# A change to a kernel

A Trainium2 kernel in raw Bass. Each change is traced through the code before it is run; then its result is given, and at the end why.

## The inputs

From the reference program:

~~~python
D_MODEL = 1024
BATCH = 1
SEQ = 1024
DEPTH = 1
DEC_BATCH = 8
DEC_SEQ = 1
PAST_LEN = 256
PAGE_SIZE = 128
SSM_INNER = 2 * D_MODEL
SSM_HEAD_DIM = 64
SSM_HEADS = SSM_INNER // SSM_HEAD_DIM
SSM_GROUPS = 4
SSM_STATE = 128
SSM_CONV = 4
SSM_CHUNK = 128
SSM_GN = SSM_GROUPS * SSM_STATE
SSM_CONV_DIM = SSM_INNER + 2 * SSM_GN
ATTN_HEAD_DIM = 64
ATTN_HEADS = D_MODEL // ATTN_HEAD_DIM
ATTN_KV_HEADS = 4
ATTN_WIDTH = ATTN_HEADS * ATTN_HEAD_DIM
IDX_HEADS = 4
IDX_DIM = 64
IDX_WEIGHT_SCALE = IDX_HEADS ** -0.5 * IDX_DIM ** -0.5
TOPK_MAX = 256
Q_BLOCK = 128
ROPE_THETA = 10000.0
FFN_HIDDEN = ((8 * D_MODEL + 3 * 256 - 1) // (3 * 256)) * 256
NORM_EPS = 1e-6
IN_SPLITS = (SSM_INNER, SSM_INNER, SSM_GN, SSM_GN, SSM_HEADS,
             ATTN_WIDTH, ATTN_KV_HEADS * ATTN_HEAD_DIM, ATTN_KV_HEADS * ATTN_HEAD_DIM,
             IDX_HEADS * IDX_DIM, IDX_DIM, IDX_HEADS, D_MODEL, D_MODEL)
IN_DIM = sum(IN_SPLITS)
kernel_name = 'ssd_dsa_gated_hybrid_step'
~~~

The reference program's inputs, by name, type and shape:

~~~text
x_prompt: float32 [1, 1024, 1024]
x_sample: float32 [8, 1, 1024]
cache_k: float32 [1, 20, 128, 4, 64]
cache_v: float32 [1, 20, 128, 4, 64]
cache_kidx: float32 [1, 20, 128, 64]
state_conv: float32 [1, 8, 3, 3072]
state_ssm: float32 [1, 8, 32, 64, 128]
page_table: int32 [8, 2]
c_prompt: float32 [1, 1024]
c_sample: float32 [8, 1024]
w_ada: float32 [1, 1024, 6144]
b_ada: float32 [1, 6144]
norm1_g: float32 [1, 1024]
w_in: float32 [1, 1024, 9060]
conv_w: float32 [1, 4, 3072]
conv_b: float32 [1, 3072]
dt_bias: float32 [1, 32]
a_log: float32 [1, 32]
d_skip: float32 [1, 32]
ssm_norm_g: float32 [1, 2048]
w_proj_ssm: float32 [1, 2048, 1024]
w_proj_attn: float32 [1, 1024, 1024]
w_out: float32 [1, 1024, 1024]
norm2_g: float32 [1, 1024]
w_ffn_in: float32 [1, 1024, 5632]
w_ffn_out: float32 [1, 2816, 1024]
final_g: float32 [1024]
~~~

## The kernel

This version passes the check below. Parts that the changes do not touch are left out, as marked.

~~~python
from contextlib import ExitStack
import concourse.bass as bass
from concourse import mybir
F32 = mybir.dt.float32
F32R = mybir.dt.float32r
I32 = mybir.dt.int32
BF16 = mybir.dt.bfloat16
ALU = mybir.AluOpType
ACT = mybir.ActivationFunctionType
AX = mybir.AxisListType
P = 128
D = 1024
SEQ, DEC = 1024, 8
NT = SEQ + DEC
TT = SEQ // P
KB = D // P
TC, CW = 3, NT // 3
EPS = 1e-6
INNER, HEADS, HD, GROUPS, NST, CONV = 2048, 32, 64, 4, 128, 4
# ... lines 20 to 25 left out
NPAGE = PAST // PAGE
SKEYS = PAST + 1
TOPK = min(256, SEQ // 4)
# ... lines 29 to 35 left out
FAR = -3.0e38
OFF = -1.0e30
# ... lines 38 to 44 left out
def weight_slabs(A):
# ... lines 46 to 48 left out
    def k8(at, n=256):
        return lambda s: s.rearrange("p (k n) -> p k n", k=KB)[:, :, at:at + n]
# ... lines 51 to 77 left out
def ring_load(K, eng, stage, used):
    first, last = K.span[stage]
    for n in range(first + RING, min(last + RING, len(K.slabs))):
        eng.wait_ge(*used(n - RING - first))
        for place, src in K.slabs[n]:
            eng.dma_start(place(K.ring[:, n % RING, :]), src).then_inc(K.landed[n % RING], 16)
def slab_of(K, n, k=KB):
    return K.ring[:, n % RING, :].rearrange("p (k n) -> p k n", k=k)
def modulation(K):
    nc, A, ps = K.nc, K.A, K.ps
    first, last = K.span["ada"]
    with ExitStack() as ctx:
        def sb(name, shape):
            return ctx.enter_context(nc.sbuf_tensor(name, shape, F32))
        c_rows = sb("c_rows", [9, D])
        c_silu = sb("c_silu", [9, D])
        cT = K.cT
        mod = sb("mod", [9, 2 * D])
        vec_rows = sb("vec_rows", [P, 2, P])
        c_in, vec_in, mod_b = K.sem("c_in"), K.sem("vec_in"), K.sem("mod_bias_in")
        silu_done, cT_ps, cT_done = K.sem("c_silu_done"), K.sem("cT_in_psum"), K.sem("cT_done")
# ... lines 99 to 105 stand in the diff
            sp.dma_start(c_rows[0:1, :], A["c_prompt"]).then_inc(c_in, 16)
            sp.dma_start(c_rows[1:9, :], A["c_sample"]).then_inc(c_in, 16)
            sp.dma_start(K.ident[:], A["k_ident"]).then_inc(K.ident_in, 16)
            for n in range(RING):
                for place, src in K.slabs[n]:
                    sp.dma_start(place(K.ring[:, n, :]), src).then_inc(K.landed[n], 16)
            sp.dma_start(mod[:, :], A["b_ada"][0, 0:2 * D].partition_broadcast(9)).then_inc(mod_b, 16)
            rows = ((0, 0, A["conv_w"][0].rearrange("i (b p) -> (i b) p", p=P), 96),
# ... lines 114 to 117 left out
            for part, r0, src, n in rows:
                sp.dma_start(vec_rows[r0:r0 + n, part, :], src).then_inc(vec_in, 16)
            for dst, name in ((K.le, "k_le"), (K.gt, "k_gt"), (K.ones, "k_ones"), (K.diag_off, "k_diag_off")):
# ... lines 121 to 130 left out
        def _(pe):
            pe.wait_ge(K.ident_in, 16)
            pe.wait_ge(silu_done, 1)
            for k in range(KB):
                mm = nc.tensor.transpose(ps[:, 7, 9 * k:9 * k + 9], c_silu[:, P * k:P * k + P], K.ident[0:9, 0:9])
            mm.then_inc(cT_ps, 1)
            pe.wait_ge(cT_done, 1)
            for n in range(first, last):
                i = n - first
                pe.wait_ge(*ring_landed(K, n))
# ... lines 141 to 147 stand in the diff
            nc.tensor.transpose(ps[:, 4, 0:120], vec_rows[0:120, 0, :], K.ident[0:120, 0:120])
            nc.tensor.transpose(ps[:, 4, 120:152], vec_rows[0:32, 1, :], K.ident[0:32, 0:32]).then_inc(vec_ps, 1)
            pe.wait_ge(summed, last - first)
            for a, part in enumerate((0, 1)):
                for k in range(KB):
                    mm = nc.tensor.transpose(ps[:, 5, (8 * a + k) * 9:(8 * a + k) * 9 + 9],
                                             mod[:, D * part + P * k:D * part + P * k + P], K.ident[0:9, 0:9])
            mm.then_inc(modT_ps, 1)
# ... lines 156 to 162 stand in the diff
                nc.vector.tensor_tensor(mod[:, 256 * i:256 * i + 256], ps[0:9, i % 2, 0:256],
                                        mod[:, 256 * i:256 * i + 256], ALU.add).then_inc(summed, 1)
            dve.wait_ge(vec_ps, 1)
            nc.vector.tensor_copy(K.vecs[:], ps[:, 4, 0:152]).then_inc(step, 1)
            dve.wait_ge(modT_ps, 1)
            nc.vector.tensor_copy(K.modT[:, 0:2].rearrange("p a k s -> p (a k s)"), ps[:, 5, 0:144]).then_inc(step, 1)
            dve.wait_ge(step, 2)
            sc = K.modT[:, 1, :, :]
            nc.vector.tensor_scalar(sc, sc, 1.0, None, ALU.add).then_inc(step, 1)
            dve.wait_ge(step, 3)
            g = K.vecs[:, 120:128].unsqueeze(2).to_broadcast([P, KB, 9])
            nc.vector.tensor_tensor(sc, sc, g, ALU.mult)
def norm_stage(K, tag, which, hT, source):
    nc, ps = K.nc, K.ps
    with ExitStack() as ctx:
        def sb(name, shape):
            return ctx.enter_context(nc.sbuf_tensor(tag + name, shape, F32))
        x = sb("x", [P, 3, D])
        xn = sb("xn", [P, 2, D])
        sq = sb("sq", [P, D])
# ... lines 183 to 187 left out
        block = ctx.enter_context(nc.Block())
# ... lines 189 to 196 left out
        def _(act):
            def square(t):
# ... lines 199 to 202 left out
                nc.scalar.activation(sq[0:r, :], x[0:r, t % 3, :], ACT.Square,
                                     accum_out=stat[0:r, 0, t:t + 1]).then_inc(squared, 1)
                act.wait_ge(mean, t + 1)
                nc.scalar.activation(stat[0:r, 2, t:t + 1], stat[0:r, 1, t:t + 1], ACT.Sqrt).then_inc(root, 1)
            def move(t):
                for h in range(2):
                    act.wait_ge(turned, 2 * t + h + 1)
                    for j in range(4):
                        k = 4 * h + j
                        mv = nc.scalar.activation(hT[:, k, P * t:P * t + P], ps[:, 2 * (t % 2) + h, P * j:P * j + P],
                                                  ACT.Identity, bias=K.modT[:, 2 * which, k, 0:1],
# ... lines 214 to 257 left out
def project(K, hT, T):
    nc, A, ps = K.nc, K.A, K.ps
# ... lines 260 to 262 left out
    with ExitStack() as ctx:
        def sb(name, shape):
            return ctx.enter_context(nc.sbuf_tensor(name, shape, F32))
# ... lines 266 to 312 left out
        def _(act):
            def rows(s):
                for t in range(9):
# ... lines 316 to 320 left out
                    nc.scalar.copy(dst, ps[0:r, (9 * s + t) % 4, 0:n]).then_inc(out_of_ps, 1)
# ... lines 322 to 381 left out
        def _(pe):
            def gemm_slab(s):
                n = first + s
                w = slab_of(K, n)
# ... lines 386 to 395 left out
            def turn_slab(s):
                for u in range(units_before[s], units_before[s + 1]):
# ... lines 398 to 400 left out
                    for j in range(4):
                        t = 4 * h + j
                        pe.wait_ge(rotated, roped_before[s] + t + 1)
                        mm = nc.tensor.transpose(ps[0:w, 4 + u % 3, P * j:P * j + P], src(t), K.ident[:])
                    mm.then_inc(turned, 1)
            gemm_slab(0)
            w = slab_of(K, first)
            for k in range(KB):
                mm = nc.tensor.matmul(ps[0:HEADS, 7, 0:DEC], w[:, k, 0:HEADS], hT[:, k, SEQ:NT],
# ... lines 410 to 415 left out
BIAS_AT = [P * i * (i + 1) // 2 for i in range(TT + 1)]
def select(K, hT, T):
    nc, A, ps = K.nc, K.A, K.ps
    first, last = K.span["gates"]
    with ExitStack() as ctx:
# ... lines 421 to 437 stand in the diff
        fill = []
# ... lines 439 to 445 stand in the diff
            order += [("index", IH * (i - 2) + h) for h in range(IH)]
# ... lines 447 to 452 stand in the diff
        @block.sync
        def _(sp):
            def used(i):
# ... lines 456 to 460 left out
        def _(pool):
            v, n = nc.gpsimd, [0]
            def link(ins):
                n[0] += 1
                ins.then_inc(score_step, 1)
# ... lines 466 to 474 stand in the diff
                    to = term[:, 0:L] if h else sc
                    v.tensor_tensor(to, relu[:, h, 0:L], w, ALU.mult).then_inc(relu_used, 1)
                    pool.wait_ge(relu_used, IH * (i - 2) + h + 1)
                    if h:
                        link(v.tensor_tensor(sc, sc, term[:, 0:L], ALU.add))
                v.tensor_tensor(sc[:, L - P:L], sc[:, L - P:L], K.diag_off[:], ALU.add).then_inc(score_done, 1)
        @block.tensor
        def _(pe):
            for kind, u in order:
                if kind == "index":
# ... lines 485 to 487 left out
                    rows = slice(HD * (h % 2), HD * (h % 2) + HD)
                    for c0 in range(0, P * (i + 1), 512):
                        n = min(512, P * (i + 1) - c0)
                        mm = nc.tensor.matmul(ps[:, 4 + 2 * (u % 2) + c0 // 512, 0:n],
                                              T.qiT[rows, h // 2, P * i:P * i + P], T.kiT[rows, c0:c0 + n],
                                              start=True, stop=True)
                    mm.then_inc(idx_ps, 1)
                else:
                    j = place[kind, u]
                    if j >= 4:
                        pe.wait_ge(*emptied(j - 4))
                    if kind == "mod":
# ... lines 500 to 507 stand in the diff
                        f, c = u // TC, u % TC
                        if u % (2 * TC) == 0:
                            pe.wait_ge(*ring_landed(K, first + 24 + f // 2))
                        w = slab_of(K, first + 24 + f // 2)
# ... lines 512 to 519 left out
                    w = slab_of(K, first + 3 * n)
# ... lines 521 to 525 left out
        def _(act):
            for kind, u in order:
                if kind == "index":
                    i, h = units[u]
                    L = P * (i + 1)
# ... lines 531 to 533 left out
                    nc.scalar.activation(relu[:, h, 0:L], ps[:, 4 + 2 * (u % 2):6 + 2 * (u % 2), :]
                                         .rearrange("p a n -> p (a n)")[:, 0:L], ACT.Relu).then_inc(relu_done, 1)
                elif kind == "xbc":
# ... lines 537 to 539 left out
                    nc.scalar.copy(xbc[:, u % 2, :], ps[:, place[kind, u] % 4, 0:CW]).then_inc(xbc_kept, 1)
                    act.wait_ge(xbc_kept, u + 1)
                    c = u % TC
                    act.dma_start(A["s_xbc"][u // TC, :, CW * c:CW * c + CW], xbc[:, u % 2, :]).then_inc(xbc_out[u % 2], 16)
                elif kind == "mod":
# ... lines 545 to 551 stand in the diff
                    n, fb, c = groups[u]
                    b = 2 * n + fb
                    act.wait_ge(gemm, u + 1)
                    if c == 0 and b >= 2:
                        act.wait_ge(sig_out[b % 2], 16 * (b // 2))
                    nc.scalar.activation(sig[:, b % 2, CW * c:CW * c + CW], ps[:, place[kind, u] % 4, 0:CW],
# ... lines 558 to 566 left out
        def _(dve):
            n = [0]
            def link(ins):
                n[0] += 1
                ins.then_inc(step, 1)
                dve.wait_ge(step, n[0])
            v = nc.vector
# ... lines 574 to 599 stand in the diff
        def sb(name, shape):
            return ctx.enter_context(nc.sbuf_tensor(name, shape, F32))
        prob = sb("prob", [P, 2, SEQ])
        probT = sb("probT", [P, 2, SEQ])
        y = sb("y", [P, 2, D])
        k_hi, k_lo = (ctx.enter_context(nc.sbuf_tensor(n, [P, KVH, SEQ], F32R)) for n in ("k_hi", "k_lo"))
        q_both = ctx.enter_context(nc.sbuf_tensor("q_both", [P, 2, AH // 2, P], F32R))
# ... lines 607 to 612 left out
        block = ctx.enter_context(nc.Block())
# ... lines 614 to 616 left out
        def chunks(i):
            L = P * (i + 1)
            if L <= 512:
                return 0, [(0, L)]
            at = P if L < 7 * P else 0
            return at, [(0, 512 - at), (512 - at, L)]
        @block.gpsimd
        def _(pool):
            half = AH // 2
            for i in range(TT):
                cols = slice(P * i, P * i + P)
# ... lines 628 to 633 left out
                for g in range(2):
# ... lines 635 to 639 left out
                    for odd in range(2):
                        own, other = slice(HD * odd, HD * odd + HD), slice(HD * (1 - odd), HD * (1 - odd) + HD)
# ... lines 642 to 644 left out
                        nc.gpsimd.tensor_copy(out[own, odd], q[own]).then_inc(q_rounded, 1)
                        pool.wait_ge(q_rounded, n + 1)
                        nc.gpsimd.tensor_tensor(out[other, odd], q[own], out[own, odd].bitcast(F32),
# ... lines 648 to 658 left out
        for e, (kind, q, _) in enumerate(events):
            seen[kind, q] = e
        def bank_free(eng, e):
            if e >= 3:
                kind, q, _ = events[e - 3]
                eng.wait_ge(t_moved if kind == "prob" else y_moved, q + 1)
        @block.tensor
        def _(pe):
            def qk_unit(n):
# ... lines 668 to 673 left out
                at, parts = chunks(i)
# ... lines 675 to 724 left out
        def _(dve):
            def logit(n):
                i = tile(n)
                L = P * (i + 1)
# ... lines 729 to 731 left out
                nc.vector.tensor_tensor_reduce(
                    out=prob[:, n % 2, 0:L], in0=ps[:, 2 * (n % 2):2 * (n % 2) + 2, :].rearrange("p a n -> p (a n)")[:, chunks(i)[0]:chunks(i)[0] + L],
                    in1=T.bias[:, BIAS_AT[i]:BIAS_AT[i] + L], scale=1.0, scalar=FAR, op0=ALU.add, op1=ALU.max,
                    accum_out=top[:, n % 2:n % 2 + 1]).then_inc(logits, 1)
# ... lines 736 to 754 left out
        def _(act):
            e = 0
            def move(upto):
                nonlocal e
                while e < upto:
                    kind, q, n = events[e]
                    if kind == "prob":
# ... lines 762 to 767 left out
                        nc.scalar.copy(probT[:, n % 2, P * b0:P * b0 + w], ps[:, 4 + e % 3, 0:w]).then_inc(t_moved, 1)
# ... lines 769 to 774 left out
            def exp(n):
                L = P * (tile(n) + 1)
# ... lines 777 to 779 left out
                nc.scalar.activation(prob[:, n % 2, 0:L], prob[:, n % 2, 0:L], ACT.Exp, bias=nbias[:, n % 2:n % 2 + 1],
                                     scale=ATT_SCALE, accum_out=total[:, n % 2:n % 2 + 1]).then_inc(probs, 1)
# ... lines 782 to 786 left out
def attend_samples(K, T):
    nc, A, ps = K.nc, K.A, K.ps
    KP = 2
    with ExitStack() as ctx:
        def sb(name, shape, dt=F32):
            return ctx.enter_context(nc.sbuf_tensor(name, shape, dt))
# ... lines 793 to 801 left out
        who, whoT = sb("who", [DEC, P]), sb("whoT", [P, DEC])
# ... lines 803 to 809 left out
        step = K.sem("sample_step")
# ... lines 811 to 818 left out
        def _(sp):
            sp.dma_start(pages[:], A["page_table"].rearrange("b j -> (b j)").unsqueeze(0)).then_inc(table_in, 16)
            sp.dma_start(who[:], A["k_who"]).then_inc(who_in, 16)
            sp.dma_start(A["s_att"].rearrange("k p n -> p k n")[:, :, 0:SEQ], T.qT[:, :, 0:SEQ]).then_inc(y_out, 16)
            sp.wait_ge(table_in, 16)
            for cache, dst, done in (("cache_kidx", ipage, i_in), ("cache_k", kpage, k_in), ("cache_v", vpage, v_in)):
                n_pool = A[cache].shape[1]
                for b in range(DEC):
                    for j in range(NPAGE):
                        at = sp.value_load(pages[0:1, NPAGE * b + j:NPAGE * b + j + 1], min_val=0, max_val=n_pool - 1)
# ... lines 829 to 832 left out
            sp.dma_start(A["s_att"].rearrange("k p n -> p k n")[:, :, SEQ:NT], T.qT[:, :, SEQ:NT]).then_inc(y_out, 16)
            sp.wait_ge(y_out, 32)
        @block.tensor
        def _(pe):
            tr, mm = nc.tensor.transpose, nc.tensor.matmul
            i8, i4 = K.ident[0:DEC, 0:DEC], K.ident[0:DEC, 0:DEC]
            pe.wait_ge(step, 1)
# ... lines 840 to 848 left out
            tr(ps[:, 0, 128:136], who[:], i8).then_inc(pe_small, 1)
# ... lines 850 to 899 left out
        def _(act):
# ... lines 901 to 914 left out
            nc.scalar.activation(sp_[:], sp_[:], ACT.Exp, bias=stat[:, 1:2], scale=ATT_SCALE,
                                 accum_out=stat[:, 2:3]).then_inc(exp_done, 1)
        @block.vector
        def _(dve):
            n = [0]
            v = nc.vector
            def link(ins):
                n[0] += 1
                ins.then_inc(step, 1)
                dve.wait_ge(step, n[0])
# ... lines 925 to 932 left out
            for p in range(KP):
                for g in range(2):
                    off = P * p + gq * (2 * p + g)
                    rows = slice(HD * g, HD * g + HD)
# ... lines 937 to 946 left out
            cur = ssc
            for r in range(STOPK // 8):
                link(v.max(s8[:], cur[:]))
                if r < STOPK // 8 - 1:
                    link(v.match_replace(swk[:], s8[:], cur[:], FAR))
                    cur = swk
            thr = s8[:, 7:8]
            link(v.tensor_scalar(swk[:], ssc[:], thr, None, ALU.is_gt, ALU.add, accum_out=scount[:, 0:1]))
            link(v.tensor_scalar(scount[:, 1:2], scount[:, 0:1], -1.0, float(STOPK), ALU.mult, ALU.add))
            link(v.tensor_scalar(seq_[:], ssc[:], thr, None, ALU.is_equal))
            link(v.tensor_tensor_scan(scu[:], K.ones[0:DEC, 0:1].to_broadcast([DEC, SKEYS]), seq_[:], 0.0, ALU.mult, ALU.add))
            link(v.scalar_tensor_tensor(scu[:], scu[:], scount[:, 1:2], seq_[:], ALU.is_le, ALU.mult))
            link(v.scalar_tensor_tensor(swk[:], swk[:], -1.0, scu[:], ALU.add, ALU.add))
            v.tensor_scalar(sbias[:], swk[:], -OFF, None, ALU.mult).then_inc(biased, 1)
# ... lines 961 to 967 left out
            v.tensor_scalar(sdiag[:], K.ident[:], sp_[:, PAST:SKEYS], None, ALU.mult).then_inc(diag_done, 1)
# ... lines 969 to 972 left out
            for p in range(KP):
                for g in range(2):
                    for odd in range(2):
                        kv = 2 * p + g
                        src = ps[HD * g:HD * g + HD, 6 + p, 0:P].rearrange("p (b k a o) -> p k a o b", k=KVH, a=2, o=2)
                        c = v.tensor_copy(T.qT[HD * odd:HD * odd + HD, 2 * kv:2 * kv + 2, SEQ:NT], src[:, kv, :, odd, :])
            c.then_inc(y_done, 1)
def steps(K, S):
    nc, A, ps = K.nc, K.A, K.ps
    NC = TT * HEADS
    W = NC + DEC
    with ExitStack() as ctx:
        def sb(name, shape):
            return ctx.enter_context(nc.sbuf_tensor(name, shape, F32))
        u, e, z, t, p = (sb("dt_" + n, [P, W]) for n in "uezts")
        a_row, a_col = sb("a_row", [P, HEADS]), sb("a_col", [HEADS, 1])
# ... lines 989 to 998 stand in the diff
        arg_ready, exp_done, a_done = K.sem("dt_arg"), K.sem("dt_exp"), K.sem("a_exp")
        dta_done, sums, decays = K.sem("dta_done"), K.sem("decay_sums"), K.sem("decays_done")
        sdec_arg, sdec, spread_ps = K.sem("sdecay_arg"), K.sem("sdecay_done"), K.sem("spread_in_psum")
        block = ctx.enter_context(nc.Block())
        @block.sync
        def _(sp):
            sp.dma_start(head_x[:], A["k_head"]).then_inc(head_in, 16)
            sp.dma_start(mod[:], A["s_mod"]).then_inc(mod_in, 16)
            sp.dma_start(mod_bias[:], A["b_ada"][0, 2 * D:6 * D].partition_broadcast(9)).then_inc(mod_in, 16)
# ... lines 1008 to 1013 left out
        def _(act):
# ... lines 1015 to 1021 left out
            for bank, dst in ((0, S.e_acs[:].rearrange("p c h -> p (c h)")), (1, d_end[:]),
                              (2, S.c_dec[:].rearrange("p c h -> p (c h)"))):
                nc.scalar.activation(dst, ps[:, bank, 0:NC], ACT.Exp).then_inc(decays, 1)
            for b in range(4):
                r, bank = P if b % 2 == 0 else DEC, 4 + 2 * (b % 2)
                act.wait_ge(gate_ps, b + 1)
                nc.scalar.copy(gate_sb[0:r, b, :], ps[0:r, bank:bank + 2, :].rearrange("p a n -> p (a n)")).then_inc(gate_done, 1)
        @block.gpsimd
        def _(pool):
# ... lines 1031 to 1050 stand in the diff
            gates(0)
            gates(1)
            pe.wait_ge(dta_done, 1)
# ... lines 1054 to 1056 left out
            nc.tensor.matmul(ps[:, 2, 0:NC], K.ones[:], dta, start=True, stop=True).then_inc(sums, 1)
# ... lines 1058 to 1064 left out
            pe.wait_ge(mod_done, 3)
# ... lines 1066 to 1069 left out
        def _(dve):
            n = [0]
            v = nc.vector
            def link(ins):
# ... lines 1074 to 1079 stand in the diff
            link(v.tensor_scalar(u[0:HEADS, NC:W], K.dtT_raw[:], K.heads_col[:, 0:1], None, ALU.add))
            v.scalar_tensor_tensor(e[:], u[:], -1.0, u[:], ALU.mult, ALU.min).then_inc(arg_ready, 1)
            dve.wait_ge(exp_done, 1)
# ... lines 1083 to 1096 left out
            v.tensor_tensor(S.dta[:], dt3, a_row[:].unsqueeze(1).to_broadcast([P, TT, HEADS]), ALU.mult).then_inc(dta_done, 1)
# ... lines 1098 to 1105 left out
            sc = K.modT[:, 3, :, :]
            v.tensor_scalar(sc, sc, 1.0, None, ALU.add).then_inc(modT_step, 1)
            dve.wait_ge(modT_step, 2)
            v.tensor_tensor(sc, sc, K.vecs[:, 128:136].unsqueeze(2).to_broadcast([P, KB, 9]), ALU.mult)
# ... lines 1110 to 1112 left out
def ssm(K, hT, S):
    nc, A, ps = K.nc, K.A, K.ps
# ... lines 1115 to 1117 left out
    with ExitStack() as ctx:
        def sb(name, shape):
            return ctx.enter_context(nc.sbuf_tensor(name, shape, F32))
        pre = sb("pre", [P, 2, PW])
        posts = sb("post", [P, 2, FBS, SEQ])
# ... lines 1123 to 1167 left out
        before = [sum(here[:c]) for c in range(TT + 1)]
# ... lines 1169 to 1177 left out
        def _(sp):
            def load_slab(g, i):
                n = slab(g, i) + RING
                if n < len(K.slabs):
                    sp.wait_ge(*((gemm, 18 * (g - 1) + 6 * (i + 1)) if i < 3 else (zs_ps, 2 * g + i - 2)))
                    for place, src in K.slabs[n]:
                        sp.dma_start(place(K.ring[:, n % RING, :]), src).then_inc(K.landed[n % RING], 16)
# ... lines 1185 to 1449 left out
        def _(act):
# ... lines 1451 to 1455 left out
            def keep(g, j):
# ... lines 1457 to 1461 left out
                a.copy(pre[:, f % 2, CONV - 1 + CW * c:CONV - 1 + CW * c + CW], ps[:, 6 + u % 2, 0:CW]).then_inc(pre_done, 1)
            def decay(g, c):
# ... lines 1464 to 1467 left out
                a.copy(xt[:], ps[:, 3, :]).then_inc(xt_done, 1)
# ... lines 1469 to 1491 left out
            def keep_final(g):
# ... lines 1493 to 1495 left out
                a.copy(fin[:].rearrange("p k n -> p (k n)"), ps[:, 4, :]).then_inc(fin_done, 1)
# ... lines 1497 to 1542 left out
        def _(dve):
            v = nc.vector
            nconv, nss, ny = [0], [0], [0]
            def link(ins, sem, count):
                count[0] += 1
                ins.then_inc(sem, 1)
                dve.wait_ge(sem, count[0])
            nconv[0] = 1
            def convolve(g, f):
# ... lines 1552 to 1560 left out
                v.tensor_copy(tail[:, f, :], src[:, SEQ:PW]).then_inc(tails, 1)
# ... lines 1562 to 1726 left out
class SplitRing:
# ... lines 1728 to 1736 left out
    def load(self, eng, n):
# ... lines 1738 to 1742 left out
        for at, src in parts:
            dst = self.raw[:, n % 2, :].rearrange("p (k n) -> p k n", n=256 if nk == KB else 512)
            w = src.shape[2]
            eng.dma_start(dst[:, 0:nk, at:at + w], src).then_inc(self.landed[n % 2], 16)
# ... lines 1747 to 1772 left out
        mm = nc.tensor.matmul(out, al, bh, start=False, stop=(i == len(terms) - 1))
    return mm
def merge(K, W, merged):
    nc, A, ps = K.nc, K.A, K.ps
# ... lines 1777 to 1779 left out
    with ExitStack() as ctx:
        def sb(name, shape, dt=F32):
            return ctx.enter_context(nc.sbuf_tensor(name, shape, dt))
# ... lines 1783 to 1785 left out
        part = sb("m_part", [P, 2, CW])
# ... lines 1787 to 1851 left out
        def _(dve):
# ... lines 1853 to 1860 left out
            for u in range(NU):
# ... lines 1862 to 1867 left out
                bank, to = ps[:, u % 8, 0:CW], merged[:, b, cols]
                dve.wait_ge(gemm, u + 1)
                if s == 0:
                    v.tensor_copy(to, bank).then_inc(freed, 1)
# ... lines 1872 to 1877 left out
                v.tensor_tensor(part[:, u % 2, :], bank, to if s == 1 else other, first_op).then_inc(freed, 1)
                dve.wait_ge(freed, u + 1)
                v.tensor_tensor(to, part[:, u % 2, :], other if s == 1 else to, second_op).then_inc(done, 1)
def project_out(K, W, merged, source):
    nc, A, ps = K.nc, K.A, K.ps
    first = W.span["out"][0]
    with ExitStack() as ctx:
        def sb(name, shape, dt=F32):
            return ctx.enter_context(nc.sbuf_tensor(name, shape, dt))
# ... lines 1887 to 1889 left out
        part = sb("o_part", [P, 2, 256])
# ... lines 1891 to 1908 left out
        def _(act):
            for t in range(9):
                nc.scalar.copy(hi[:, :, token_cols(t)], merged[:, :, token_cols(t)]).then_inc(hi_done, 1)
# ... lines 1912 to 1929 left out
        def _(dve):
# ... lines 1931 to 1939 left out
            for s in range(4):
                for t in range(9):
# ... lines 1942 to 1949 left out
                    v.tensor_tensor(x[0:r, t, cols], x[0:r, t, cols], part[0:r, u % 2, :], ALU.add).then_inc(added, 1)
def second_norm(K, W, x, hi, lo):
    nc, A, ps = K.nc, K.A, K.ps
    shift, scale = K.modT[:, 2, :, :], K.modT[:, 3, :, :]
    with ExitStack() as ctx:
        def sb(name, shape):
            return ctx.enter_context(nc.sbuf_tensor("n2" + name, shape, F32))
# ... lines 1957 to 1973 left out
        def _(act):
            def square(t):
# ... lines 1976 to 1979 left out
                nc.scalar.activation(sq[0:r, :], x[0:r, t, :], ACT.Square,
                                     accum_out=stat[0:r, 0, t:t + 1]).then_inc(squared, 1)
# ... lines 1982 to 1996 left out
        def _(dve):
            v = nc.vector
            def divide(t):
                r = rows_of(t)
                dve.wait_ge(squared, t + 1)
                v.tensor_scalar(stat[0:r, 1, t:t + 1], stat[0:r, 0, t:t + 1], 1.0 / D, EPS, ALU.mult, ALU.add).then_inc(mean, 1)
# ... lines 2003 to 2008 left out
            def part(t):
# ... lines 2010 to 2048 left out
def ffn(K, W, x, h_hi, h_lo):
    nc, A, ps = K.nc, K.A, K.ps
    first = W.span["ffn"][0]
    parts = ffn_parts()
    with ExitStack() as ctx:
        def sb(name, shape, dt=F32):
            return ctx.enter_context(nc.sbuf_tensor(name, shape, dt))
# ... lines 2056 to 2062 left out
        up, silu_done, act_done = K.sem("hidden_sums"), K.sem("silu_done"), K.sem("hidden_done")
# ... lines 2064 to 2088 left out
        def _(pe):
            n, i, d = first, 0, 0
            for f0, nf in parts:
                for f in range(nf):
                    pe.wait_ge(W.split, n + 1)
                    wh, wl = W.pair(n)
                    for c in range(TC):
# ... lines 2096 to 2102 left out
                        mm.then_inc(up, 1)
# ... lines 2104 to 2119 left out
        def _(act):
            for i in range(TC * FB):
                act.wait_ge(up, i + 1)
# ... lines 2123 to 2125 left out
            for t in range(9):
# ... lines 2127 to 2130 left out
                nc.scalar.activation(ps[0:r, 4:6, :].rearrange("p a n -> p (a n)"), x[0:r, t, :], ACT.Square,
                                     accum_out=stat[0:r, 0, t:t + 1]).then_inc(squared, 1)
# ... lines 2133 to 2135 left out
        def _(dve):
            v = nc.vector
            def final(t):
                r = rows_of(t)
                dve.wait_ge(squared, t + 1)
                v.tensor_scalar(stat[0:r, 1, t:t + 1], stat[0:r, 0, t:t + 1], 1.0 / D, EPS, ALU.mult, ALU.add).then_inc(mean, 1)
# ... lines 2142 to 2149 left out
            for f0, nf in parts:
                for f in range(nf):
                    for c in range(TC):
                        cols = slice(CW * c, CW * c + CW)
# ... lines 2154 to 2163 left out
                for h in range(2):
                    for t in range(9):
                        r, cols = rows_of(t), slice(512 * h, 512 * h + 512)
# ... lines 2167 to 2176 left out
def program(nc, A):
    K = Chip()
    K.nc, K.A = nc, A
    K.slabs, K.span = weight_slabs(A)
    A["s_sig"] = nc.dram_tensor("s_sig", (2 * KB, P, NT), F32, kind="Internal").ap()
    A["s_att"] = nc.dram_tensor("s_att", (KB, P, NT), F32, kind="Internal").ap()
# ... lines 2183 to 2189 stand in the diff
            return (into or ctx).enter_context(nc.sbuf_tensor(name, shape, F32))
        K.lent = []
        kept = lambda name: ctx.enter_context(nc.semaphore(name))
# ... lines 2193 to 2204 left out
        K.sem = lend
# ... lines 2206 to 2210 left out
        K.store_sem = stores.__getitem__
        K.ps = ctx.enter_context(nc.psum_tensor("ps", [P, 8, 512], F32))
        K.landed = [kept(f"slab_landed{i}") for i in range(RING)]
        K.ident_in, K.const_in = kept("ident_in"), kept("const_in")
# ... lines 2215 to 2221 stand in the diff
            return xp[P * t:P * t + P, :] if t < TT else xs
        with ExitStack() as first:
            K.ring = sb("ring", [P, RING, SLAB], first)
            K.le, K.gt, K.ones, K.diag_off = (sb(n, [P, P], first) for n in ("le", "gt", "ones", "diag_off"))
# ... lines 2226 to 2230 left out
            with ExitStack() as att:
                T = Chip()
# ... lines 2233 to 2235 left out
                T.q_s, T.k_s = sb("q_s", [DEC, D], att), sb("k_s", [DEC, KVH * HD], att)
                T.qi_s, T.ki_s = sb("qi_s", [DEC, IH * HD], att), sb("ki_s", [DEC, HD], att)
                T.dt_raw, T.dtT_raw = K.dt_raw, K.dtT_raw
                with ExitStack() as keys:
                    T.kT = sb("kT", [P, KVH, SEQ], keys)
                    T.bias = keys.enter_context(nc.sbuf_tensor("sel_bias", [P, BIAS_AT[TT]], BF16))
                    with ExitStack() as index:
                        T.kiT, T.qiT = sb("kiT", [P, SEQ], index), sb("qiT", [P, 2, SEQ], index)
# ... lines 2244 to 2258 left out
        with ExitStack() as second:
            W = SplitRing(K, second, lambda name: second.enter_context(nc.semaphore(name)))
# ... lines 2261 to 2264 left out
            with ExitStack() as mlp:
                x1 = sb("x1", [P, 9, D], mlp)
                h_hi, h_lo = (mlp.enter_context(nc.sbuf_tensor(n, [P, KB, NT], F32R)) for n in ("h_hi", "h_lo"))
# ... lines 2268 to 2305 left out
    arrays, A = {}, {}
# ... lines 2307 to 2310 left out
        A[name] = nc.dram_tensor(f"in_{name}", a.shape, _mybir.dt.from_np(a.dtype), kind="ExternalInput").ap()
    for name, shape in _OUTS:
        A[name] = nc.dram_tensor(f"out_{name}", shape, F32, kind="ExternalOutput").ap()
# ... lines 2314 to 2316 left out
~~~

## The check

Each version is built for the chip and then run in the instruction-level simulator with its race detector on. The run must end, and the outputs must be finite and agree with the reference within bounds. A version can fail by a data race, a semaphore race, a deadlock, NaN or inf, wrong values, a read of memory that it has not written, or a refusal by the build. The simulator fills memory that was never written with NaN and refuses most reads of bytes that still belong to an earlier tile.

## Change 1, to the kernel above

~~~diff
--- before.py
+++ after.py
@@ -99,7 +99,7 @@
         vec_ps = K.sem("vec_in_psum")
         prod, summed = K.sem("mod_product"), K.sem("mod_summed")
         modT_ps, modT_done = K.sem("modT_in_psum"), K.sem("modT_done")
-        step = K.sem("mod_vector_step")
+        step, cT_clear = K.sem("mod_vector_step"), K.sem("cT_cleared")
         block = ctx.enter_context(nc.Block())
         @block.sync
         def _(sp):
@@ -141,7 +141,7 @@
                 if i >= 2:
                     pe.wait_ge(summed, i - 1)
                 for k in range(KB):
-                    mm = nc.tensor.matmul(ps[0:9, i % 2, 0:256], cT[:, k, :], slab_of(K, n)[:, k, :],
+                    mm = nc.tensor.matmul(ps[0:9, i % 2, 0:256], cT[:, k, 0:9], slab_of(K, n)[:, k, :],
                                           start=(k == 0), stop=(k == KB - 1))
                 mm.then_inc(prod, 1)
             pe.wait_ge(vec_in, 80)
@@ -156,7 +156,9 @@
         @block.vector
         def _(dve):
             dve.wait_ge(cT_ps, 1)
-            nc.vector.tensor_copy(cT[:].rearrange("p k s -> p (k s)"), ps[:, 7, 0:72]).then_inc(cT_done, 1)
+            nc.vector.memset(cT[:], 0.0).then_inc(cT_clear, 1)
+            dve.wait_ge(cT_clear, 1)
+            nc.vector.tensor_copy(cT[:, :, 0:9], ps[:, 7, 0:72].rearrange("p (k s) -> p k s", k=KB)).then_inc(cT_done, 1)
             dve.wait_ge(mod_b, 16)
             for i in range(last - first):
                 dve.wait_ge(prod, i + 1)
@@ -421,17 +423,20 @@
         def sb(name, shape):
             return ctx.enter_context(nc.sbuf_tensor(name, shape, F32))
         relu = sb("relu", [P, IH, SEQ])
-        score, term = sb("score", [P, 2, SEQ]), sb("score_term", [P, SEQ])
-        work, eq, cum = (sb(n, [P, SEQ]) for n in ("work", "eq", "cum"))
-        top8, count = sb("top8", [P, 2, 8]), sb("count", [P, 2])
+        score, term = sb("score", [P, BIAS_AT[TT] - BIAS_AT[2]]), sb("score_term", [P, SEQ])
+        above, equal = (ctx.enter_context(nc.sbuf_tensor(n, [P, SEQ], mybir.dt.uint8)) for n in ("above", "equal"))
+        cum = sb("cum", [P, SEQ])
+        reached = ctx.enter_context(nc.sbuf_tensor("reached", [P, BIAS_AT[TT] - BIAS_AT[5]], mybir.dt.uint8))
+        thr, drop = (ctx.enter_context(nc.sbuf_tensor(n, [P, TT], I32)) for n in ("threshold_bits", "dropped_bit"))
+        count, room = sb("count", [P, TT]), sb("room", [P, TT])
         sig = sb("sig", [P, 2, NT])
         xbc = sb("xbc_out", [P, 2, CW])
         xbc_sum, xbc_kept, xbc_out = K.sem("xbc0_sums"), K.sem("xbc0_kept"), [K.sem(f"xbc0_stored{i}") for i in range(2)]
-        mod_new = sb("mod_new", [9, 2, 256])
+        mod_new = sb("mod_new", [P, 2, 256])
         gemm, sig_done, sig_out = K.sem("gate_sums"), K.sem("gate_sigmoids"), [K.store_sem(f"gate_out{i}") for i in range(2)]
         idx_ps, relu_done, relu_used = K.sem("index_in_psum"), K.sem("index_relus"), K.sem("index_relus_used")
         step = K.sem("select_step")
-        score_step, score_done, picked = K.sem("score_step"), K.sem("score_done"), K.sem("keys_picked")
+        score_step, score_done = K.sem("score_step"), K.sem("score_done")
         mod_sum, mod_kept, mod_out = K.sem("mod_sums"), K.sem("mod_kept"), [K.store_sem(f"mod_stored{i}") for i in range(2)]
         block = ctx.enter_context(nc.Block())
         groups = [(n, fb, c) for n in range(8) for fb in range(2) for c in range(TC)]
@@ -439,7 +444,7 @@
         for n in range(8):
             fill += [("gate", 6 * n + j) for j in range(6)] + [("mod", 2 * n + j) for j in range(2)]
         fill += [("xbc", j) for j in range(6 * TC)]
-        take = dict(zip(range(2, TT), (6, 9, 10, 12, 14, 31)))
+        take = dict(zip(range(2, TT), (2, 2, 3, 3, 4, 68)))
         units = [(i, h) for i in range(2, TT) for h in range(IH)]
         order, g = [], 0
         for i in range(2, TT):
@@ -447,6 +452,9 @@
             order += fill[g:g + take[i]]
             g += take[i]
         place = {f: j for j, f in enumerate(fill)}
+        def score_of(i):
+            at = BIAS_AT[i] - BIAS_AT[2]
+            return score[:, at:at + P * (i + 1)]
         def emptied(j):
             kind, u = fill[j]
             return {"gate": sig_done, "mod": mod_kept, "xbc": xbc_kept}[kind], u + 1
@@ -466,9 +474,7 @@
                 pool.wait_ge(score_step, n[0])
             for i in range(2, TT):
                 L = P * (i + 1)
-                sc = score[:, i % 2, 0:L]
-                if i >= 4:
-                    pool.wait_ge(picked, i - 3)
+                sc = score_of(i)
                 for h in range(IH):
                     pool.wait_ge(relu_done, IH * (i - 2) + h + 1)
                     w = T.wi[:, i, h:h + 1].to_broadcast([P, L])
@@ -500,8 +506,9 @@
                         n = first + 3 * (u // 2) + 1 + u % 2
                         pe.wait_ge(*ring_landed(K, n))
                         for k in range(KB):
-                            mm = nc.tensor.matmul(ps[0:9, j % 4, 0:256], K.cT[:, k, :], slab_of(K, n)[:, k, :],
-                                                  start=(k == 0), stop=(k == KB - 1))
+                            r = 32 * (k % 4)
+                            mm = nc.tensor.matmul(ps[r:r + 32, j % 4, 0:256], K.cT[:, k, :], slab_of(K, n)[:, k, :],
+                                                  start=(k < 4), stop=(k >= 4))
                         mm.then_inc(mod_sum, 1)
                         continue
                     if kind == "xbc":
@@ -545,7 +552,7 @@
                     act.wait_ge(mod_sum, u + 1)
                     if u >= 2:
                         act.wait_ge(mod_out[u % 2], 16 * (u // 2))
-                    nc.scalar.copy(mod_new[:, u % 2, :], ps[0:9, place[kind, u] % 4, 0:256]).then_inc(mod_kept, 1)
+                    nc.scalar.copy(mod_new[:, u % 2, :], ps[:, place[kind, u] % 4, 0:256]).then_inc(mod_kept, 1)
                     act.wait_ge(mod_kept, u + 1)
                     act.dma_start(A["s_mod"][:, 256 * u:256 * u + 256], mod_new[:, u % 2, :]).then_inc(mod_out[u % 2], 16)
                 else:
@@ -574,26 +581,39 @@
             link(v.tensor_copy(T.bias[:, 0:P], K.diag_off[:]))
             link(v.memset(T.bias[:, P:2 * P], 0.0))
             link(v.tensor_copy(T.bias[:, 2 * P:3 * P], K.diag_off[:]))
-            for i in range(2, TT):
-                L = P * (i + 1)
-                sc, wk, e, cu = score[:, i % 2, 0:L], work[:, 0:L], eq[:, 0:L], cum[:, 0:L]
-                dve.wait_ge(score_done, i - 1)
-                cur = sc
-                for r in range(TOPK // 8):
-                    m8 = top8[:, r % 2, :]
-                    link(v.max(m8, cur))
-                    if r < TOPK // 8 - 1:
-                        link(v.match_replace(wk, m8, cur, FAR))
-                        cur = wk
-                thr = m8[:, 7:8]
-                link(v.tensor_scalar(wk, sc, thr, None, ALU.is_gt, ALU.add, accum_out=count[:, 0:1]))
-                link(v.tensor_scalar(count[:, 1:2], count[:, 0:1], -1.0, float(TOPK), ALU.mult, ALU.add))
-                v.tensor_scalar(e, sc, thr, None, ALU.is_equal).then_inc(picked, 1)
-                dve.wait_ge(picked, i - 1)
-                link(v.tensor_tensor_scan(cu, K.ones[:, 0:1].to_broadcast([P, L]), e, 0.0, ALU.mult, ALU.add))
-                link(v.scalar_tensor_tensor(cu, cu, count[:, 1:2], e, ALU.is_le, ALU.mult))
-                link(v.scalar_tensor_tensor(wk, wk, -1.0, cu, ALU.add, ALU.add))
-                link(v.tensor_scalar(T.bias[:, BIAS_AT[i]:BIAS_AT[i] + L], wk, -OFF, None, ALU.mult))
+            thr_f = thr[:].bitcast(F32)
+            def tally(blocks):
+                for i in blocks:
+                    at = BIAS_AT[i] - BIAS_AT[blocks[0]]
+                    a = v.tensor_scalar(reached[:, at:at + P * (i + 1)], score_of(i), thr_f[:, i:i + 1], None, ALU.is_ge, ALU.add,
+                                        accum_out=count[:, i:i + 1])
+                link(a)
+            for blocks in ((2, 3, 4), (5, 6, 7)):
+                own = slice(blocks[0], blocks[-1] + 1)
+                link(v.memset(thr_f[:, own], 0.0))
+                dve.wait_ge(score_done, blocks[-1] - 1)
+                tally(blocks)
+                link(v.tensor_scalar(thr[:, own], count[:, own], TOPK - 0.5, -1.0, ALU.is_lt, ALU.mult))
+                link(v.tensor_scalar(thr[:, own], thr[:, own], 1 << 30, None, ALU.bitwise_xor))
+                for b in range(30, -1, -1):
+                    tally(blocks)
+                    link(v.tensor_scalar(drop[:, own], count[:, own], TOPK - 0.5, float(1 << b), ALU.is_lt, ALU.mult))
+                    if b:
+                        link(v.scalar_tensor_tensor(thr[:, own], drop[:, own], 1 << (b - 1), thr[:, own],
+                                                    ALU.bitwise_xor, ALU.bitwise_xor))
+                    else:
+                        link(v.tensor_tensor(thr[:, own], thr[:, own], drop[:, own], ALU.bitwise_xor))
+                for i in blocks:
+                    L = P * (i + 1)
+                    sc, t = score_of(i), thr_f[:, i:i + 1]
+                    up, e, cu = above[:, 0:L], equal[:, 0:L], cum[:, 0:L]
+                    link(v.tensor_scalar(up, sc, t, None, ALU.is_gt, ALU.add, accum_out=count[:, i:i + 1]))
+                    link(v.tensor_scalar(room[:, i:i + 1], count[:, i:i + 1], -1.0, float(TOPK), ALU.mult, ALU.add))
+                    link(v.tensor_scalar(e, sc, t, None, ALU.is_equal))
+                    link(v.tensor_tensor_scan(cu, K.ones[:, 0:1].to_broadcast([P, L]), e, 0.0, ALU.mult, ALU.add))
+                    link(v.scalar_tensor_tensor(cu, cu, room[:, i:i + 1], e, ALU.is_le, ALU.mult))
+                    link(v.scalar_tensor_tensor(cu, up, -1.0, cu, ALU.add, ALU.add))
+                    link(v.tensor_scalar(T.bias[:, BIAS_AT[i]:BIAS_AT[i] + L], cu, -OFF, None, ALU.mult))
 def attend(K, T):
     nc, ps = K.nc, K.ps
     with ExitStack() as ctx:
@@ -989,10 +1009,11 @@
         head_x = sb("head_x", [HEADS, INNER])
         spread = sb("spread", [HEADS, 17])
         d_end = sb("d_end", [P, NC])
-        mod = sb("mod3", [9, 4 * D])
+        mod = sb("mod3", [P, 4 * D])
+        who = sb("mod_who", [P, 9])
         mod_bias = sb("mod_bias", [9, 4 * D])
         gate_sb = sb("gate_sb", [P, 4, D])
-        mod_done = K.sem("mod_done")
+        mod_done, who_done = K.sem("mod_done"), K.sem("mod_who_done")
         mod_in, modT_ps, modT_step = K.sem("mod3_in"), K.sem("modT_in_psum"), K.sem("modT_step")
         gate_ps, gate_done, gate_out = K.sem("gate_in_psum"), K.sem("gate_done"), K.sem("gate_stored")
         head_in, step = K.sem("head_in"), K.sem("dt_step")
@@ -1031,20 +1052,21 @@
             pool.wait_ge(mod_in, 32)
             for c0, n in ((D, 2 * D), (0, D), (3 * D, D)):
                 cols = slice(c0, c0 + n)
-                nc.gpsimd.tensor_tensor(mod[:, cols], mod[:, cols], mod_bias[:, cols], ALU.add).then_inc(mod_done, 1)
+                nc.gpsimd.tensor_tensor(mod[0:9, cols], mod[0:9, cols], mod_bias[:, cols], ALU.add).then_inc(mod_done, 1)
         @block.tensor
         def _(pe):
             pe.wait_ge(mod_done, 1)
+            pe.wait_ge(who_done, 4)
             for a, part in enumerate((1, 2)):
                 for k in range(KB):
-                    mm = nc.tensor.transpose(ps[:, 3, 272 + (8 * a + k) * 9:272 + (8 * a + k) * 9 + 9],
-                                             mod[:, D * part + P * k:D * part + P * k + P], K.ident[0:9, 0:9])
+                    mm = nc.tensor.matmul(ps[:, 3, 272 + (8 * a + k) * 9:272 + (8 * a + k) * 9 + 9],
+                                          mod[:, D * part + P * k:D * part + P * k + P], who[:], start=True, stop=True)
             mm.then_inc(modT_ps, 1)
             def gates(b):
                 base, r, bank = (0 if b < 2 else 3 * D), (P if b % 2 == 0 else DEC), 4 + 2 * (b % 2)
-                who = K.ident[0:9, 0:1].to_broadcast([9, P]) if b % 2 == 0 else K.ident[0:9, 1:9]
+                rows = who[:, 0:1].to_broadcast([P, P]) if b % 2 == 0 else who[:, 1:9]
                 for h in range(2):
-                    mm = nc.tensor.matmul(ps[0:r, bank + h, :], who, mod[:, base + 512 * h:base + 512 * h + 512],
+                    mm = nc.tensor.matmul(ps[0:r, bank + h, :], rows, mod[:, base + 512 * h:base + 512 * h + 512],
                                           start=True, stop=True)
                 mm.then_inc(gate_ps, 1)
             pe.wait_ge(mod_done, 2)
@@ -1074,6 +1096,10 @@
                 n[0] += 1
                 ins.then_inc(step, 1)
                 dve.wait_ge(step, n[0])
+            v.tensor_copy(who[:], K.ident[:, 0:9]).then_inc(who_done, 1)
+            for q in range(1, 4):
+                dve.wait_ge(who_done, q)
+                v.tensor_tensor(who[:], who[:], K.ident[:, 32 * q:32 * q + 9], ALU.add).then_inc(who_done, 1)
             link(v.memset(u[:, NC:W], 0.0))
             link(v.tensor_tensor(u[:, 0:NC].rearrange("p (c h) -> p c h", h=HEADS), K.dt_raw[:],
                                  K.heads_row[:, 0, :].unsqueeze(1).to_broadcast([P, TT, HEADS]), ALU.add))
@@ -2183,7 +2209,7 @@
     A["s_ssm"] = nc.dram_tensor("s_ssm", (2 * KB, P, SEQ), F32, kind="Internal").ap()
     A["s_x1"] = nc.dram_tensor("s_x1", (NT, D), F32, kind="Internal").ap()
     A["s_xbc"] = nc.dram_tensor("s_xbc", (6, P, NT), F32, kind="Internal").ap()
-    A["s_mod"] = nc.dram_tensor("s_mod", (9, 4 * D), F32, kind="Internal").ap()
+    A["s_mod"] = nc.dram_tensor("s_mod", (P, 4 * D), F32, kind="Internal").ap()
     A["s_gates"] = nc.dram_tensor("s_gates", (4, P, D), F32, kind="Internal").ap()
     with ExitStack() as ctx:
         def sb(name, shape, into=None):
@@ -2215,7 +2241,7 @@
         K.ident = sb("ident", [P, P])
         K.vecs = sb("vecs", [P, 152])
         K.modT = sb("modT", [P, 4, KB, 9])
-        K.cT = sb("cT", [P, KB, 9])
+        K.cT = sb("cT", [P, KB, 32])
         K.ysT = sb("ysT", [P, INNER // P, DEC])
         xp, xs = A["x_prompt"][0], A["x_sample"][:, 0]
         def x_tile(t):
~~~

### Trace

1. The hunks in order.
- `modulation`: new semaphore `cT_clear`; the matmul takes `cT[:, k, 0:9]`; `cT` is zeroed, then filled in columns 0:9 from bank 7.
- `select` buffers: `score` becomes [P, 4224] fp32 and `count` [P, TT]; new `above`, `equal`, `reached` (uint8), `thr`, `drop` (int32), `room`; `mod_new` gets 128 partitions; `picked` is removed.
- `take` becomes (2, 2, 3, 3, 4, 68); `score_of(i)` is added; GpSimd loses the wait on `picked`.
- The "mod" matmuls write `ps[r:r+32, j%4, 0:256]`; ScalarE copies all 128 partitions and stores them to `s_mod`.
- The VectorE selection becomes a bitwise search for the threshold.
- `steps`: `mod` is [P, 4096]; new `who`, `who_done`; transposes become matmuls against `who`; `gates` uses `who`.
- `s_mod` is (P, 4096), `K.cT` is [P, 8, 32].

2. `cT`. The memset increments `cT_clear`, VectorE waits for 1, then copies 8 × 9 = 72 columns and raises `cT_done`, which TensorE already awaits. Columns 9:32 are zero before any read.

3. `take` and the slab ring. `fill` holds 8 × 8 + 18 = 82 entries; old sum 82, new sum 2+2+3+3+4+68 = 82. The relative order of `fill` is unchanged, so `place`, `emptied(j - 4)` and slab consumption keep their counts. Fill units use banks 0 to 3, index units banks 4 to 7. Index units wait on `relu` being used by GpSimd, which no longer waits on VectorE, so a dependency vanished and no cycle was added. The index waits (485 to 487, 531 to 533) are left out.

4. `score_of`. `BIAS_AT` is 128 × (0, 1, 3, 6, 10, 15, 21, 28, 36). Block 2 lies at 0 with 384 columns, block 5 at 1536 with 768, block 7 at 3200 with 1024, ending at 4224. The regions are disjoint, so the removed `picked` wait guarded a reuse that is gone. The VectorE wait on `picked` ordered `e` before the scan; `link` now does that. `score_done` reaches i − 1 after block i; the waits are 3 for block 4 and 6 for block 7. Each `score_done` instruction follows its block's linked adds, and GpSimd waits on `relu_used` between them.

5. `tally`. Are unlinked instructions in conflict? For (2, 3, 4) `reached` is written at 0:384, 384:896, 896:1536; for (5, 6, 7) at 0:768, 768:1664, 1664:2688, and the size is 128 × 21 = 2688. `count` columns differ. Only the last is linked. The Trainium skill, "PSUM — Partial Sum Buffer", gives VectorE's queue as strict FIFO, and "VectorE: DVE Perf Modes" warns that a read straight after a write needs a semaphore or one intervening VectorE instruction. The wait in `link(a)` is for the last of the three instructions, and in a strict FIFO queue that covers the earlier two: `count[:, 2]`, `count[:, 3]` and `count[:, 4]` are all behind the semaphore wait. All three reads are covered.

6. The search by hand. With `thr` = 0.0 the count is of scores ≥ 0. If it is ≥ 256, `thr` = 0 × −1 = −0.0, stored as int 0, then 0x40000000. Otherwise −1 = 0xFFFFFFFF, then 0xBFFFFFFF.
- Positive, b = 30: test 2.0; too few gives `drop` = 2^30, exact in fp32; `thr` = drop ^ 2^29 ^ thr clears bit 30 and sets bit 29. At b = 0 the bit is cleared on failure. The end is the largest pattern with count ≥ 256, the 256th score. Reaching NaN would need 256 scores above 2^127.
- Negative, b = 30: test about −2; too few sets bit 30 again and clears bit 29; enough leaves it clear. The undecided lower bits are ones, so the end is the smallest magnitude with count ≥ 256. One bit of the pattern is always clear during a test; 0xFFBFFFFF (NaN) needs every test to fail down to b = 23, but 0xFEFFFFFF (about −1.7e38) at b = 24 is exceeded by all L ≥ 384 scores if `diag_off` is near `OFF`. Its contents are left out.
- Rows of blocks 2 to 7 have at least 257 causal keys, so the threshold is a real score. `up`, `room` and the tie scan then repeat the earlier arithmetic with 0/1 values in uint8.

7. Operand legality. The bitwise instructions have int32 in and out with integer immediates below 2^31; the comparisons mix fp32 inputs with uint8 or int32 outputs. `accum_out` stays fp32, and pointer scalars are fp32 through `thr_f`. All SBUF inputs start at partition 0. Raw-bit immediates are supported on this engine; whether the builder accepts one in `scalar_tensor_tensor`, or uint8 beside an accumulator, the Trainium skill does not say. This stays an open risk, not a shown fault.

8. The "mod" matmuls. k = 0..3 start groups at partitions 0, 32, 64, 96; k = 4..7 accumulate onto them. Does a later start clear an earlier group? The PSUM page of the Trainium skill says the zero region is the bank times the written quadrants, and groups in different quadrants are independent. Each output is exactly one quadrant, M = 32. All 128 partitions × 256 columns are written, rows 9:32 of each quadrant with zeros (finite weights), so the copy reads nothing unwritten. Column position 96 is among the listed tile positions; the bus table notes a fault for one high-half routing, a small risk. All operands start at row 0, so no second row tile exists. The bank wait `emptied(j - 4)` precedes them.

9. `steps`. Sixteen mod units fill all 4096 columns of `s_mod` on 128 rows. The bias is added on rows 0:9 only, hence once. `who[p, s]` is 1 for p = s + 32q: copy (1), three adds each behind `who_done` ≥ q, final value 4. TensorE waits for 4 before any use, `gates` included. `mod.T @ who` sums the four partial products: output [128, 9] at columns 272 to 416 of bank 3, each with start and stop; later starts clear bits, not data. Rows 9:128 of `mod` are ordered through `mod_in` 32, GpSimd, `mod_done`. In `gates`, `rows` is [128, 128] or [128, 8], K = 128 on both operands. Other readers of `mod` in left-out lines cannot be checked.

10. Space in `select`, bytes per partition. Old: 8192 + 12288 + 64 + 8 = 20552. New: 16896 + 2048 + 4096 + 2688 + 128 = 25856. Growth is 5304, plus 736 for `cT`. `mod_new` and `mod` reserved all partitions already; `who` is tiny. The total cannot be formed.

11. Weighing. No printed line shows a race, cycle, unwritten read or wrong value. The riskiest new access is the four-quadrant accumulation in one bank, closed by `ps[r:r + 32, ...]` with `start=(k < 4)`; next come `tally`'s reads, closed by `link(a)`. Remaining risks are a refusal of the integer operands or 6 KB more SBUF. The forecast is a pass.

Verdict before the run: it passes the check (chance of passing: 62 in 100).

### Result

The version passed the check. It also gave the right result on a Trainium2 chip.

## Why change 1 passed

A near version failed with a data race:

~~~text
RaceCondition: Single-core race (core 0)
WRITE(above) without proper synchronization with prior op WRITE(above) which is DVE instruction #311, but this WRITE is only synchronized with DVE instructions through #310.
Prior Instruction I-3605 : DVE TensorScalarPtr wait:S[score_done]>=3 out=[dt.bfloat16@above_set:[[1024, 128], [1, 384]], dt.float32@count_set+2:[[8, 128], [1, 1]]] in=[dt.float32@score_set:[[4224, 128], [1, 384]], dt.float32@threshold_bits_set+2:[[8, 128], [1, 1]]] op0=AluOpType.is_ge reverse0=False op1=AluOpType.add reverse1=False apply_transpose=False is_tensor_scalar_addr=False is_scalar_tensor_tensor=False is_tensor_tensor_scan=False negate_second_output=False 
[cut]
~~~

From that version to this one:

~~~diff
--- before.py
+++ after.py
@@ -425,6 +425,7 @@
         relu = sb("relu", [P, IH, SEQ])
         score, term = sb("score", [P, BIAS_AT[TT] - BIAS_AT[2]]), sb("score_term", [P, SEQ])
-        above, equal = (ctx.enter_context(nc.sbuf_tensor(n, [P, SEQ], BF16)) for n in ("above", "equal"))
+        above, equal = (ctx.enter_context(nc.sbuf_tensor(n, [P, SEQ], mybir.dt.uint8)) for n in ("above", "equal"))
         cum = sb("cum", [P, SEQ])
+        reached = ctx.enter_context(nc.sbuf_tensor("reached", [P, BIAS_AT[TT] - BIAS_AT[5]], mybir.dt.uint8))
         thr, drop = (ctx.enter_context(nc.sbuf_tensor(n, [P, TT], I32)) for n in ("threshold_bits", "dropped_bit"))
         count, room = sb("count", [P, TT]), sb("room", [P, TT])
@@ -584,5 +585,6 @@
             def tally(blocks):
                 for i in blocks:
-                    a = v.tensor_scalar(above[:, 0:P * (i + 1)], score_of(i), thr_f[:, i:i + 1], None, ALU.is_ge, ALU.add,
+                    at = BIAS_AT[i] - BIAS_AT[blocks[0]]
+                    a = v.tensor_scalar(reached[:, at:at + P * (i + 1)], score_of(i), thr_f[:, i:i + 1], None, ALU.is_ge, ALU.add,
                                         accum_out=count[:, i:i + 1])
                 link(a)
~~~

The weakest place is `tally`: three `tensor_scalar` instructions are issued back to back on VectorE and only the last goes through `link(a)`. The rule comes from the message: two VectorE writes to the same bytes need a wait or an explicit drain between them, even though they are on one engine.

In the near version all three wrote `above[:, 0:P * (i + 1)]` from column 0. I-3605 waits on `score_done>=3`, writes 384 columns of `above` and accumulates into `count_set+2`, so it is block 2 of the first `tally`. The later write is cut from the message; it is likely block 3, whose 512 columns cover the same 384, ordered only through #310.

Here `at = BIAS_AT[i] - BIAS_AT[blocks[0]]` gives each block its own range of `reached`: 0:384, 384:896, 896:1536, then 0:768, 768:1664, 1664:2688, which is the size allocated. The next round rewrites those ranges only after `link(a)`. `above` is still written once a block, as `up`, but each time inside `link`.

The Trainium skill, "VectorE: DVE Perf Modes", gives a same-engine hazard for a read after a write and does not say so for a write after a write. The overlapped bytes were not read before `up` replaced them; the near version on a chip is not run.

The trace in hindsight. The forecast was right. Step 5 decided it: it ran the `reached` offsets for both groups, found them disjoint and covered the `count` reads by the wait in `link(a)`. Step 11 ranked that place second, behind the four-quadrant accumulation. 

The result settles the doubts of steps 7, 8 and 10: the build took the integer immediates and the uint8 output beside `accum_out`, the added 5304 and 736 bytes fit, and outputs at partition 96 gave the right result on the chip. Step 3 (the index waits), step 6 (the contents of `diag_off`) and step 9 (other readers of `mod`) rested on left-out lines.

To carry over. When a change issues several VectorE instructions with one semaphore after the last, list the byte range of every output, an unused main output beside `accum_out` included, and check that the ranges are disjoint: the race detector does not take queue order as ordering two VectorE writes.
